# A change to a kernel

A Trainium2 kernel in Tile. Each change is traced through the code before it is run; then its result is given, and at the end why.

## The inputs

From the reference program:

~~~python
D_MODEL = 1024
BATCH = 1
SEQ = 1024
DEPTH = 1
DEC_BATCH = 1
DEC_SEQ = 64
PAST_LEN = 256
CHUNK = 64
CONV_W = 4
FFN_CONV_W = 3
EPS = 1e-6
GDN_HEADS = 8
GDN_DK = 128
GDN_DV = 128
GDN_QK = GDN_HEADS * GDN_DK
GDN_V = GDN_HEADS * GDN_DV
SSD_INNER = 2 * D_MODEL
SSD_HEADDIM = 64
SSD_HEADS = SSD_INNER // SSD_HEADDIM
SSD_STATE = 128
SSD_GROUPS = 8
SSD_BC = SSD_GROUPS * SSD_STATE
D_FF = 2816
CONV_CH = 2 * GDN_QK + GDN_V + SSD_INNER + 2 * SSD_BC
IN_COLS = CONV_CH + GDN_V + SSD_INNER + 2 * GDN_HEADS + SSD_HEADS + 2 * D_MODEL
kernel_name = 'hybrid_gdn_ssd_convffn_stream_step'
_first_inputs = setup_inputs
_narrow_inputs = setup_inputs
~~~

The reference program's inputs, by name, type and shape:

~~~text
x_prompt: float32 [1, 1024, 1024]
x_sample: float32 [1, 64, 1024]
state_conv_mix: float32 [1, 1, 3, 7168]
state_gdn: float32 [1, 1, 8, 128, 128]
state_ssd: float32 [1, 1, 32, 128, 64]
state_conv_ffn: float32 [1, 1, 2, 5632]
c_prompt: float32 [1, 1024]
c_sample: float32 [1, 1024]
w_ada: float32 [1, 1024, 6144]
b_ada: float32 [1, 6144]
w_norm_mix: float32 [1, 1024]
w_in: float32 [1, 1024, 12336]
w_conv_mix: float32 [1, 4, 7168]
b_conv_mix: float32 [1, 7168]
gdn_a_log: float32 [1, 8]
gdn_dt_bias: float32 [1, 8]
gdn_norm: float32 [1, 128]
ssd_a_log: float32 [1, 32]
ssd_dt_bias: float32 [1, 32]
ssd_d: float32 [1, 32]
ssd_norm: float32 [1, 2048]
w_branch_gdn: float32 [1, 1024, 1024]
w_branch_ssd: float32 [1, 2048, 1024]
w_out: float32 [1, 1024, 1024]
w_norm_ffn: float32 [1, 1024]
w_ffn_up: float32 [1, 1024, 5632]
w_ffn_conv: float32 [1, 3, 5632]
b_ffn_conv: float32 [1, 5632]
w_ffn_down: float32 [1, 2816, 1024]
w_norm_final: float32 [1024]
~~~

## The kernel

This version passes the check below. Parts that the changes do not touch are left out, as marked.

~~~python
from contextlib import ExitStack
import concourse.bass as bass
import concourse.tile as tile
from concourse import mybir
F32 = mybir.dt.float32
F32R = mybir.dt.float32r
I32 = mybir.dt.int32
AF = mybir.ActivationFunctionType
ALU = mybir.AluOpType
PSUM = bass.MemoryType.PSUM
DRAM = bass.MemoryType.DRAM
P = 128
TP = 1024
TS = 64
T = TP + TS
NC = 9
TC = NC * P
SEGS = [(0, 364), (364, 728), (728, 1088)]
S0 = TP + 3
CW = S0 + TS
TW = 1156
SEG9 = [(0, 384), (384, 768), (768, 1152)]
KT = 8
LAT = {"pre": 9.5, "dec": 1.6, "dec2": 27.6, "l2": 16.0, "g0": 0.8, "e": 11.0, "kk": 1.0, "solve": 68.0, "inv": 1.8,
       "r": 1.6, "u": 1.7, "s": 2.5, "on": 18.4, "v": 9.0, "e2": 27.6, "s0": 5.6, "d0": 5.0, "w": 6.0, "r1": 2.0, "r2": 2.0}
MAN = {mybir.EngineType.PE}
ORDER = ["KFBFQCFXFxFV", "FKBFQCXFxFV"]
LAST = "BCFXx" + "F" * 9
AHEAD = 3
NH = 8
NG = 8
EPS = 1e-6
NEG = -1e30
Q0, K0, V0, X0, B0, C0, ZG0, ZS0 = 0, 8, 16, 24, 40, 48, 56, 64
def body(tc, I, O):
    nc = tc.nc
    ctx = ExitStack()
    pe, act, dve, pool, sp = nc.tensor, nc.scalar, nc.vector, nc.gpsimd, nc.sync
    cnt = [0]
    def tl(pl, shape, tag, dt=F32, **kw):
        cnt[0] += 1
        return pl.tile(shape, dt, name=f"{tag}_{cnt[0]}", tag=tag, **kw)
    cst = ctx.enter_context(tc.tile_pool(name="cst", bufs=1))
    wp = ctx.enter_context(tc.tile_pool(name="wp", bufs=2))
    pp = ctx.enter_context(tc.tile_pool(name="pp", bufs=1, space=PSUM))
    dr = ctx.enter_context(tc.tile_pool(name="dr", bufs=1, space=DRAM))
    def load(shape, src, tag):
        t = tl(cst, shape, tag)
        sp.dma_start(t, src)
        return t
    ones = tl(cst, [P, P], "ones")
    dve.memset(ones, 1.0)
    def bias_tile(v, tag):
        t = tl(cst, [P, 1], tag)
        dve.memset(t, v)
        return t
    b_eps = bias_tile(EPS, "beps")
    b_eps4 = bias_tile(4 * EPS, "beps4")
    ct = load([P, KT, 2], I["ct"], "ct")
    mod = tl(cst, [P, 48, 2], "mod")
    scil = tl(cst, [P, KT, 2], "scil")
    act.activation(scil, ct, AF.Tanh, scale=0.5)
    dve.scalar_tensor_tensor(out=scil, in0=scil, scalar=1.0, in1=ct, op0=ALU.add, op1=ALU.mult)
    dve.tensor_scalar(out=scil, in0=scil, scalar1=0.5, scalar2=None, op0=ALU.mult)
    def padded_silu(t):
        t = t.rearrange("p (k b) -> p k b", b=32)
        dve.memset(t, 0.0)
        dve.tensor_copy(t[:, :, 0:2], scil)
        return t
    def ada(sc, g, ws, row, tag):
        ps = tl(pp, [P, P], tag)
        for k0 in range(0, KT, 2):
            w = ws()
            sp.dma_start(w, I["wada"][g, :, k0:k0 + 2, :])
            for k in (k0, k0 + 1):
                for j in range(4):
                    pe.matmul(ps[32 * j:32 * j + 32, :], lhsT=sc[:, k, :], rhs=w[:, k - k0, j * P:(j + 1) * P],
                              start=(k == 0), stop=(k == KT - 1))
        act.copy(row, ps)
        pt = tl(pp, [P, P], tag)
        pe.transpose(pt, row, ident)
        dve.tensor_tensor(out=mod[:, 4 * g:4 * g + 4, :], in0=pt.rearrange("p (j b) -> p j b", b=32)[:, :, 0:2],
                          in1=bada[:, 4 * g:4 * g + 4].unsqueeze(2).to_broadcast([P, 4, 2]), op=ALU.add)
    def split(hi, lo, src):
        act.copy(hi, src)
        dve.tensor_tensor(out=lo, in0=src, in1=hi, op=ALU.subtract)
    def load_w(src, nk=KT):
        hi = tl(wp, [P, KT, P], "whi", F32R)
        lo = tl(wp, [P, KT, P], "wlo", F32R)
        for k0 in range(0, nk, 4):
            n = min(4, nk - k0)
            raw = tl(wp, [P, 4, P], "wraw")
            sp.dma_start(raw[:, :n], src[:, k0:k0 + n])
            split(hi[:, k0:k0 + n], lo[:, k0:k0 + n], raw[:, :n])
        return hi, lo
    def first():
        return tc.high_priority(offset=1000)
    nbank = [0]
    def bank(n=364):
        nbank[0] += 1
        tag = ("pj", "gk", "pj", "gs", "sa", "sy")[nbank[0] % 6]
        return tl(pp, [P, n], tag, bufs=2 if tag == "pj" else 1)
    def project(w, x, evac, nk=KT, k_outer=False):
        whi, wlo = w
        pss = [None] * 3
        def mm(si, k):
            s, e = SEGS[si]
            xk = x[k]
            for n, (a, b) in enumerate(((whi, 0), (whi, 1), (wlo, 0))):
                pe.matmul(pss[si][:, :e - s], lhsT=a[:, k, :], rhs=xk[:, b, s:e],
                          start=(k == 0 and n == 0), stop=(k == nk - 1 and n == 2))
        if k_outer:
            for si in range(3):
                pss[si] = bank()
            for k in range(nk):
                for si in range(3):
                    mm(si, k)
            for si, (s, e) in enumerate(SEGS):
                evac(si, s, e, pss[si])
            return
        for si, (s, e) in enumerate(SEGS):
            pss[si] = bank()
            for k in range(nk):
                mm(si, k)
            evac(si, s, e, pss[si])
    def norm_scale(a, wn, g0, p):
        dve.scalar_tensor_tensor(out=a[:, 2 * p:2 * p + 2, :], in0=mod[:, 4 * (g0 + p) + 2:4 * (g0 + p) + 4, :],
                                 scalar=1.0, in1=wn[:, 2 * p:2 * p + 2].unsqueeze(2).to_broadcast([P, 2, 2]),
                                 op0=ALU.add, op1=ALU.mult)
    def rms_act(r, ps):
        act.activation(r, ps, AF.Ln, bias=b_eps, scale=1.0 / 1024)
        act.activation(r, r, AF.Exp, scale=-0.5)
    def rms_scale(r, sq, tag):
        ps = tl(pp, [P, 512], tag)[:, :r.free_size()]
        pe.matmul(ps, lhsT=ones, rhs=sq, start=True, stop=True)
        rms_act(r, ps)
    def norm_mod(dst, t, x, r, a, k, g0, s, e, o):
        sh = mod[:, 4 * (g0 + k // 2) + k % 2, :]
        for b, (c0, c1) in enumerate(((s, min(e, TP)), (max(s, TP), e))):
            if c1 > c0:
                u, sb = t[:, c0 - o:c1 - o], sh[:, b:b + 1]
                dve.scalar_tensor_tensor(out=u, in0=x[:, c0:c1], scalar=a[:, k, b:b + 1], in1=r[:, c0 - o:c1 - o],
                                         op0=ALU.mult, op1=ALU.mult)
                act.activation(dst[:, 0, c0:c1], u, AF.Identity, bias=sb, scale=1.0)
                dve.scalar_tensor_tensor(out=dst[:, 1, c0:c1], in0=u, scalar=sb, in1=dst[:, 0, c0:c1],
                                         op0=ALU.add, op1=ALU.subtract)
    last_tanh = [None]
    def ln_exp_tables():
        inst = act.preload_act_table_set("natural_log_exp_and_others")
        tc.add_manual_dep(inst.ins, last_tanh[0].ins.name,
                          mybir.DependencyInfo(mybir.DependencyClass.NoSync, mybir.DependencyReason.DATA),
                          reason="table set after the last tanh")
    now = [0.0]
    class Task:
        def __init__(self, gen, after, lat):
            self.gen, self.after, self.lat = gen, after, lat
            self.ready, self.done, self.blocked = None, False, False
        def when(self):
            if self.ready is None and all(a.done for a in self.after):
                self.ready = now[0] + self.lat
            return self.ready
    tasks = []
    def spawn(gen, after=(), lat=0.0):
        t = Task(gen, after, lat)
        tasks.append(t)
        return t
    def mm(out, lhsT, rhs, start, stop):
        m, n = lhsT.free_size(), rhs.free_size()
        now[0] += (n / 2400.0 if lhsT.dtype == F32R else max(m, n) / 600.0)
        pe.matmul(out, lhsT=lhsT, rhs=rhs, start=start, stop=stop)
    def tr(out, in_, idn):
        now[0] += 0.107
        pe.transpose(out, in_, idn)
    def need(ok):
        while not ok():
            yield "wait"
    def weave(main):
        live = True
        while True:
            for t in tasks:
                if t.done:
                    continue
                w = t.when()
                if w is not None and w <= now[0]:
# ... lines 185 to 191 left out
                    if not t.blocked:
                        t.ready = now[0] + lat
                        break
            else:
                tasks[:] = [t for t in tasks if not t.done]
                r = "wait"
# ... lines 198 to 202 left out
                if r == "wait":
                    ws = [t.when() for t in tasks if t.when() is not None and not t.blocked]
                    if not ws:
                        if not live:
                            return
                        raise RuntimeError("nothing to do")
                    now[0] = max(now[0], min(ws))
    def project_steps(w, x, evac):
        if isinstance(w, list):
            for si, (s, e) in enumerate(SEGS):
                evac(si, s, e, w[si])
            return
        whi, wlo = w
        for si, (s, e) in enumerate(SEGS):
            ps = tl(pp, [P, 364], "pj", bufs=2)
            for k in range(KT):
                for n, (a, b) in enumerate(((whi, 0), (whi, 1), (wlo, 0))):
                    mm(ps[:, :e - s], a[:, k, :], x[k][:, b, s:e], k == 0 and n == 0, k == KT - 1 and n == 2)
                yield None
            evac(si, s, e, ps)
    RA, RB = 6, 8
    rings, slots, of = [], [0] * RA + [1] * RB, {}
    def ring_tile():
        r = slots.pop(0)
        t = tl(rings[r], [P, 2, T], "op", F32R)
        of[id(t)] = (r, t)
        return t
    def done(ts):
        slots.extend(of.pop(id(t))[0] for t in ts)
    def product(a, b):
        t = ring_tile()
        f = t.bitcast(F32)
        sp.dma_start(f[:, 1, :], a)
        sp.dma_start(f[:, 0, :], b)
        return t, f
    def prep_gdn(k, tmp):
        t, f = product(spill_o[k], spill_z[k])
        for (s, e) in SEGS:
            u = tmp()[:, :e - s]
            dve.tensor_tensor(out=u, in0=f[:, 1, s:e], in1=f[:, 0, s:e], op=ALU.mult)
            split(t[:, 0, s:e], t[:, 1, s:e], u)
        return t
    spill_o = tl(dr, [NH, P, T], "spo")
    spill_y = tl(dr, [16, P, T], "spy")
    spill_g = tl(dr, [16, P, T], "spg")
    spill_z = tl(dr, [24, P, T], "spz")
    with ExitStack() as c1:
        cg = c1.enter_context(ExitStack())
        gp = cg.enter_context(tc.tile_pool(name="gp", bufs=1))
        hp = c1.enter_context(tc.tile_pool(name="hp", bufs=1, side="right"))
        sg = c1.enter_context(tc.tile_pool(name="sg", bufs=1, side="right"))
        c1p = c1.enter_context(tc.tile_pool(name="c1p", bufs=1, side="right"))
        cv = c1.enter_context(tc.tile_pool(name="cv", bufs=1, side="right"))
        hx = [tl(hp, [P, 2, T], f"h{k}", F32R) for k in range(KT)]
        def sgt(tag):
            return tl(sg, [P, TW], tag, bufs=2 if tag == "bm" else 1)
        xs = [tl(gp, [P, TW], "v")[:, 0:T], tl(gp, [P, TW], "q", bufs=2)[:, 0:T]]
        xs += [tl(gp, [P, TC], t)[:, 0:T] for t in ("gi", "E")]
        xs += [sgt(t)[:, 0:T] for t in ("bm", "cm", "x0", "x1")]
        for k in range(KT):
            sp.dma_start(xs[k], I["xT"][k])
        ident = load([P, P], I["ident"], "ident")
        bada = load([P, 48], I["bada"], "bada")
        wnm = load([P, KT], I["wnm"], "wnm")
        wb = [tl(gp, [P, TW], "k", bufs=2) for _ in range(2)] + [tl(gp, [P, 1024], "Ub"), tl(gp, [P, TW], "q", bufs=2)]
        wb += [sgt("bm"), tl(gp, [P, TC], "NU", bufs=2)]
        wb = [w[:, 0:1024].rearrange("p (k c) -> p k c", c=512) for w in wb]
        nwb = [0]
        def next_wb():
            nwb[0] += 1
            return wb[(nwb[0] - 1) % len(wb)]
        sc = padded_silu(tl(sg, [P, 256], "xw", bufs=2))
        r0 = tl(gp, [P, TC], "NU", bufs=2)
        a1 = tl(cst, [P, KT, 2], "a1")
        early_w = []
        with tc.manual_schedule(engines=MAN):
            nps = [tl(pp, [P, 364], t) for t in ("gs", "sa", "sy")]
            for k in range(KT):
                q = tl(cv, [P, 1096], "buf", bufs=2)
                act.activation(q[:, 0:T], xs[k], AF.Square)
                for si, (s, e) in enumerate(SEGS):
                    pe.matmul(nps[si][:, :e - s], lhsT=ones, rhs=q[:, s:e], start=(k == 0), stop=(k == KT - 1))
            for si, (s, e) in enumerate(SEGS):
                rms_act(r0[:, s:e], nps[si][:, :e - s])
            early = [[tl(pp, [P, 364], t, bufs=2 if t == "pj" else 1) for t in tags]
                     for tags in (("pj", "pj", "gk"), ("gs", "sa", "sy"))]
            for p in range(5):
                if p < 4:
                    ada(sc, p, next_wb, tl(gp, [P, P], "r"), "nv")
                    norm_scale(a1, wnm, 0, p)
                if p == 0:
                    early_w += [load_w(I["wsmall"]), load_w(I["win"][K0])]
                    continue
                ks = (2 * p - 2, 2 * p - 1)
                for k in ks:
                    for s, e in SEGS:
                        norm_mod(hx[k], xs[k], xs[k], r0, a1, k, 0, s, e, 0)
                for i in range(2):
                    for k in ks:
                        for si, (s, e) in enumerate(SEGS):
                            whi, wlo = early_w[i]
                            for n, (a, b) in enumerate(((whi, 0), (whi, 1), (wlo, 0))):
                                pe.matmul(early[i][si][:, :e - s], lhsT=a[:, k, :], rhs=hx[k][:, b, s:e],
                                          start=(k == 0 and n == 0), stop=(k == KT - 1 and n == 2))
        def load1(shape, src, tag):
            t = tl(c1p, shape, tag)
            sp.dma_start(t, src)
            return t
        wcv = load1([P, 56, 4], I["wcv"], "wcv")
        bcv = load1([P, 56], I["bcv"], "bcv")
        hist = load1([P, 56, 3], I["hist"], "hist")
        bias40, na = (tl(sg, [P, 256], "xd", bufs=2)[:, 0:40] for _ in range(2))
        sp.dma_start(bias40, I["bias40"].partition_broadcast(P))
        sp.dma_start(na, I["alog40"].partition_broadcast(P))
        act.activation(na, na, AF.Exp)
        dve.tensor_scalar(out=na, in0=na, scalar1=-1.0, scalar2=None, op0=ALU.mult)
        tri = tl(gp, [P, P], "kd", bufs=2)
        sel = tl(gp, [P, P], "kd", bufs=2)
        sp.dma_start(tri, I["tri"])
        sp.dma_start(sel, I["sel"])
        wnf = load([P, KT], I["wnf"], "wnf")
        wfin = load([P, KT], I["wfin"], "wfin")
        gnorm = load([P, 1], I["gnorm"], "gnorm")
        snorm = load([P, 16], I["snorm"], "snorm")
        dskip = load([P, 16], I["dskip"], "dskip")
        ncm = tl(c1p, [P, 56, 6], "ncm")
        dve.tensor_scalar(out=dskip, in0=dskip, scalar1=0.5, scalar2=None, op0=ALU.mult)
        dve.tensor_scalar(out=gnorm, in0=gnorm, scalar1=0.5 * 128.0 ** 0.5, scalar2=None, op0=ALU.mult)
        ngam = tl(c1p, [P, NC, 40], "ngam")
        beta = tl(c1p, [P, NC, 8], "beta")
        nbeta = tl(c1p, [P, NC, 8], "nbeta")
        dt8 = tl(c1p, [P, NC, 32], "dt8")
        ebl = tl(c1p, [P, NC, 40], "ebl")
        el = tl(c1p, [P, NC, 40], "el")
        wj = tl(c1p, [P, NC, 32], "wj")
        neg = tl(c1p, [P, NC, 8], "neg")
        gdr = tl(dr, [40, TC], "gdr")
        zr = tl(gp, [P, TC], "gi")
        def small_steps(w):
            pool.memset(zr[:, T:TC], 0.0)
            yield from project_steps(w, hx, lambda si, s, e, ps: act.copy(zr[:, s:e], ps[:, :e - s]))
        def decays():
            def tmp48(t):
                return t[:, 0:NC * 48].rearrange("p (c k) -> p c k", k=48)
            pz = tl(pp, [P, NC, 48], "n")
            for c in range(NC):
                tr(pz[:, c, :], zr[0:48, c * P:(c + 1) * P], ident[0:48, 0:48])
            zz, s1, s2, s3 = (tmp48(sgt(t)) for t in ("bm", "cm", "x0", "x1"))
            dve.tensor_scalar(out=zz[:, :, 0:8], in0=pz[:, :, 0:8], scalar1=-1.0, scalar2=None, op0=ALU.mult)
            dve.tensor_tensor(out=zz[:, :, 8:48], in0=pz[:, :, 8:48],
                              in1=bias40.unsqueeze(1).to_broadcast([P, NC, 40]), op=ALU.add)
            dve.scalar_tensor_tensor(out=s1, in0=zz, scalar=-1.0, in1=zz, op0=ALU.mult, op1=ALU.max)
            act.activation(s1, s1, AF.Exp, scale=-1.0)
            dve.tensor_scalar(out=s2, in0=s1, scalar1=1.0, scalar2=None, op0=ALU.add)
            act.activation(s3, s2, AF.Ln)
            dve.scalar_tensor_tensor(out=s1, in0=s2, scalar=-1.0, in1=s1, op0=ALU.add, op1=ALU.subtract)
            act.activation(s2, s3, AF.Exp, scale=-1.0)
            dve.tensor_tensor(out=s1, in0=s1, in1=s2, op=ALU.mult)
            dve.tensor_tensor(out=s3, in0=s3, in1=s1, op=ALU.subtract)
            dve.scalar_tensor_tensor(out=zz, in0=zz, scalar=0.0, in1=s3, op0=ALU.max, op1=ALU.add)
            act.activation(beta, zz[:, :, 0:8], AF.Exp, scale=-1.0)
            dve.tensor_scalar(out=nbeta, in0=beta, scalar1=-1.0, scalar2=None, op0=ALU.mult)
            lga = tmp48(tl(gp, [P, TC], "E"))[:, :, 0:40]
            dve.tensor_tensor(out=lga, in0=zz[:, :, 8:48], in1=na.unsqueeze(1).to_broadcast([P, NC, 40]), op=ALU.mult)
            dve.memset(lga[64:128, 8, :], 0.0)
# ... lines 368 to 374 left out
            mm(pg, sel, ngam, True, True)
            act.activation(ebl, pg, AF.Exp, scale=-1.0)
            dve.tensor_tensor(out=el, in0=ngam, in1=pg, op=ALU.subtract)
            act.activation(el, el, AF.Exp)
            dve.scalar_tensor_tensor(out=wj, in0=dt8, scalar=2.0, in1=el[:, :, 8:40], op0=ALU.mult, op1=ALU.mult)
            act.activation(neg, ngam[:, :, 0:8], AF.Exp, scale=-1.0)
            dve.tensor_scalar(out=neg, in0=neg, scalar1=-1.0, scalar2=None, op0=ALU.mult)
            grow = tl(gp, [P, TC], "NU", bufs=2)
            for (s, e), tag in zip(SEG9, ("gk", "gs", "sa")):
                pr = tl(pp, [P, 512], tag)
                for c in range(s // P, e // P):
                    tr(pr[0:40, c * P - s:(c + 1) * P - s], ngam[:, c, :], ident)
                act.copy(grow[0:40, s:e], pr[0:40, :384])
            sp.dma_start(gdr, grow[0:40, :])
        sqs = []
        def sq_free():
            return all(t.done for t in sqs)
        def width(c):
            return P if c < 8 else TS
        def chunk(t, c):
            o = c * P if c < 8 else S0
            return t[:, o:o + P]
        def conv_steps(w, ti, d, ok=lambda: True):
            buf = tl(cv, [P, 1096], "buf", bufs=2)
            pool.memset(buf[:, 0:3], 0.0)
            pool.memset(d[:, CW:TW], 0.0)
            pool.tensor_copy(buf[:, 1027:1030], hist[:, ti, :])
            def evac(si, s, e, ps):
                if si < 2:
                    act.copy(buf[:, 3 + s:3 + e], ps[:, :e - s])
                else:
                    act.copy(buf[:, 3 + s:3 + TP], ps[:, :TP - s])
                    act.copy(buf[:, 1030:1094], ps[:, TP - s:T - s])
# ... lines 408 to 410 left out
                u = d[:, s:e]
                act.activation(u, buf[:, s:e], AF.Identity, bias=bcv[:, ti:ti + 1], scale=wcv[:, ti, 0:1])
                for i in range(1, 4):
                    dve.scalar_tensor_tensor(out=u, in0=buf[:, s + i:e + i], scalar=wcv[:, ti, i:i + 1], in1=u,
                                             op0=ALU.mult, op1=ALU.add)
                act.activation(buf[:, s:e], u, AF.Tanh, scale=0.5)
                dve.scalar_tensor_tensor(out=u, in0=buf[:, s:e], scalar=1.0, in1=u, op0=ALU.add, op1=ALU.mult)
            yield from project_steps(w, hx, evac)
            yield from need(ok)
        def rsqrt_row(buf, eps):
            ps = tl(pp, [P, 364], "n")
            for i in range(3):
                mm(ps[32 * i:32 * i + 32, :], ones[:, 0:32], buf[:, 364 * i:364 * i + 364], True, True)
            rs = buf[0:96, 364:728]
            act.copy(rs, ps[0:96])
# ... lines 426 to 429 left out
            xi, yi = x.bitcast(I32), y.bitcast(I32)
            dve.tensor_scalar(out=x, in0=x, scalar1=eps, scalar2=3e38, op0=ALU.add, op1=ALU.min)
            dve.tensor_scalar(out=yi, in0=xi, scalar1=1, scalar2=None, op0=ALU.logical_shift_right)
            dve.tensor_scalar(out=yi, in0=yi, scalar1=-1, scalar2=0x5f3759df, op0=ALU.mult, op1=ALU.add)
            for _ in range(3):
                dve.tensor_tensor(out=t, in0=y, in1=x, op=ALU.mult)
                dve.scalar_tensor_tensor(out=t, in0=t, scalar=-0.5, in1=y, op0=ALU.mult, op1=ALU.mult)
                dve.scalar_tensor_tensor(out=y, in0=t, scalar=1.5, in1=y, op0=ALU.add, op1=ALU.mult)
            rsd = tl(dr, [CW + 1], "rsd", bufs=2)
            sp.dma_start(rsd.rearrange("(p c) -> p c", c=13), y)
# ... lines 440 to 446 left out
        def l2norm(j, d, sq):
            yield from rsqrt_row(sq, 4 * EPS)
            dve.scalar_tensor_tensor(out=d[:, 0:CW], in0=d[:, 0:CW], scalar=(1.0, 128.0 ** -0.5)[j], in1=sq[:, 0:CW],
                                     op0=ALU.mult, op1=ALU.mult)
        def kq_steps(w, h, j):
            yield from need(lambda: h < 2 or heads[h - 2].scanned)
            d = tl(gp, [P, TW], ("k", "q")[j], bufs=2)
            yield from conv_steps(w, (K0, Q0)[j] + h, d, sq_free)
            sq = tl(cv, [P, 1096], "sq")
            act.activation(sq[:, 0:CW + 1], d[:, 0:CW + 1], AF.Square)
            t = spawn(l2norm(j, d, sq), (), LAT["l2"])
            sqs.append(t)
            if j == 0:
                heads[h].k = d
                spawn(gdn_inverse(h), (t, dec[0]), LAT["g0"])
            else:
                heads[h].q = d
                spawn(gdn_scan(h), (t, dec[0]), LAT["g0"])
        def v_steps(w, h):
            yield from need(lambda: h == 0 or heads[h - 1].norm.done)
            v = tl(gp, [P, TW], "v")
            yield from conv_steps(w, V0 + h, v)
            heads[h].v, heads[h].tv = v, now[0]
        def masked_decay(t, src, col):
            pool.affine_select(out=t, in_=src, pattern=[[0, NC], [1, P]], compare_op=ALU.is_ge, fill=-NEG,
                               base=0, channel_multiplier=-1)
            for c in range(NC):
                act.activation(t[:, c, :], t[:, c, :], AF.Exp, bias=ngam[:, c, col:col + 1], scale=-1.0)
        def chunks(t):
            return t.rearrange("p (c i) -> p c i", i=P)
        def gam_row(t, h):
            sp.dma_start(t, gdr[h, :].rearrange("(c i) -> c i", i=P).partition_broadcast(P))
        def gdn_inverse(h):
            H = heads[h]
            yield from need(lambda: h == 0 or heads[h - 1].V is not None)
            k = H.k
            NU = chunks(tl(gp, [P, TC], "NU", bufs=2))
            gam_row(NU, h)
            masked_decay(NU, NU, h)
            yield LAT["e"]
            for c0 in range(0, NC, 4):
                n = min(4, NC - c0)
                ps = tl(pp, [P, 4, P], ("n", "nv")[c0 // 4 % 2])
                for c in range(c0, c0 + n):
                    mm(ps[:, c - c0], chunk(k, c), chunk(k, c), True, True)
                for c in range(c0, c0 + n):
                    dve.scalar_tensor_tensor(out=NU[:, c, :], in0=ps[:, c - c0, :], scalar=nbeta[:, c, h:h + 1],
                                             in1=NU[:, c, :], op0=ALU.mult, op1=ALU.mult)
                yield LAT["kk"]
            dU = tl(dr, [NC, 4, 32, 32], "dU", bufs=2)
            for b in range(4):
                sp.dma_start(dU[:, b].rearrange("c j i -> j c i"), NU[32 * b:32 * b + 32, :, 32 * b:32 * b + 32])
            U = tl(gp, [P, 1024], "Ub")[0:108].rearrange("p (j i) -> p j i", i=32)
            for g in range(3):
                sp.dma_start(U[36 * g:36 * g + 36], dU.rearrange("c b j i -> (c b) j i"))
            pool.memset(U.rearrange("p j i -> p (j i)")[:, 0:1024:33], 1.0)
            X = tl(gp, [108, 32, 11], "Xb")
            sp.dma_start(X, I["xinit"])
            for i in range(1, 32):
                n = min(i, 11)
                pr = tl(gp, [P, NC * 64], "prod")[0:108]
                prv = pr[:, 0:n * (i + 1)].rearrange("p (c j) -> p c j", j=i + 1)
                dve.tensor_tensor(out=prv, in0=X[:, 0:i + 1, 0:n].rearrange("p j c -> p c j"),
                                  in1=U[:, 0:i + 1, i:i + 1].rearrange("p j o -> p o j").to_broadcast([108, n, i + 1]),
                                  op=ALU.mult)
                dve.tensor_reduce(out=X[:, i, 0:n], in_=prv, axis=mybir.AxisListType.X, op=ALU.add)
            XT = tl(gp, [P, NC * 64], "prod")[0:108, 0:352].rearrange("p (c j) -> p c j", j=32)
            dve.tensor_copy(XT, X.rearrange("p j c -> p c j"))
# ... lines 515 to 517 left out
            dXv = dXT.rearrange("(c b) j i -> c b j i", b=4)
            Tl = tl(gp, [P, NC * 64], "prod").rearrange("p (c i) -> p c i", i=64)
            pool.memset(Tl[0:32, :, 32:64], 0.0)
            for b in range(4):
                sp.dma_start(NU[32 * b:32 * b + 32, :, 32 * b:32 * b + 32], dXv[:, b, 0:32].rearrange("c j i -> j c i"))
            for b, q in ((0, 0), (1, 32), (2, 0)):
                dve.transpose(Tl[32 * b:32 * b + 32, :, q:q + 32], NU[32 * b:32 * b + 32, :, 32 * b:32 * b + 32])
            Y = tl(gp, [P, 1024], "Ub")[:, 0:NC * 64].rearrange("p (c i) -> p c i", i=64)
            yield LAT["solve"]
            ps = tl(pp, [P, NC, 32], "n")
            for c in range(NC):
                for b in (0, 64):
                    mm(ps[b + 32:b + 64, c, :], NU[b:b + 32, c, b + 32:b + 64], Tl[b:b + 32, c, 0:32], True, True)
            for b in (32, 96):
                act.copy(Y[b:b + 32, :, 0:32], ps[b:b + 32])
            yield LAT["inv"]
            ps = tl(pp, [P, NC, 32], "nv")
            for c in range(NC):
                for b in (0, 64):
                    mm(ps[b:b + 32, c, :], Y[b + 32:b + 64, c, 0:32], NU[b + 32:b + 64, c, b + 32:b + 64], True, True)
                mm(ps[32:64, c, :], NU[32:64, c, 32:64], Y[32:64, c, 0:32], True, True)
            for b in (0, 64):
                act.copy(NU[b:b + 32, :, b + 32:b + 64], ps[b:b + 32])
            act.copy(Tl[32:64, :, 0:32], ps[32:64])
            yield LAT["inv"]
            for c0, n in ((0, 8), (8, 1)):
                ps = tl(pp, [P, 8, 64], ("n", "nv")[c0 // 8])
                for c in range(c0, c0 + n):
                    mm(ps[64:128, c - c0, :], NU[0:64, c, 64:128], Tl[0:64, c, :], True, True)
                act.copy(Y[64:128, c0:c0 + n, :], ps[64:128, 0:n])
            yield LAT["inv"]
            for c0, n in ((0, 8), (8, 1)):
                ps = tl(pp, [P, 8, 64], ("n", "nv")[c0 // 8])
                for c in range(c0, c0 + n):
                    mm(ps[0:64, c - c0, :], Y[64:128, c, :], NU[64:128, c, 64:128], True, True)
                act.copy(NU[0:64, c0:c0 + n, 64:128], ps[0:64, 0:n])
            H.V = NU
        def gdn_scan(h):
            H = heads[h]
            yield from need(lambda: h == 0 or heads[h - 1].scanned)
            k, q = H.k, H.q
            gi, E = (chunks(tl(gp, [P, TC], t)) for t in ("gi", "E"))
            gam_row(gi, h)
            masked_decay(E, gi, h)
            act.activation(gi, gi, AF.Exp, scale=-1.0)
            dve.tensor_tensor(out=gi[:, 0:8, :], in0=gi[:, 0:8, :], in1=chunks(q[:, 0:TP]), op=ALU.mult)
            dve.tensor_tensor(out=gi[:, 8, :], in0=gi[:, 8, :], in1=chunk(q, 8), op=ALU.mult)
# ... lines 565 to 576 left out
            s = None
            s8 = tl(gp, [P, P], "s8")
            sp.dma_start(s8, I["sgdn"][h])
            def keys(c):
                ps = tl(pp, [P, 4, P], "gs")
                tr(ps[:, 0, :], chunk(k, c), ident)
                tr(ps[:, 1, :], chunk(v, c), ident)
                kd = tl(gp, [P, P], "kd", bufs=2)
                vt = tl(gp, [P, P], "vt")
                with first():
                    act.mul(kd, ps[:, 0, :], el[:, c, h:h + 1])
                    act.mul(vt, ps[:, 1, :], 0.5)
                return ps, kd, vt
# ... lines 590 to 592 left out
            for c in range(NC):
# ... lines 594 to 598 left out
                if s is not None:
                    mm(ps[0:w, 2, :], chunk(k, c)[:, 0:w], s, True, True)
                    r = tl(gp, [P, P], "r")
                    with first():
                        dve.scalar_tensor_tensor(out=r[0:w], in0=ps[0:w, 2, :], scalar=neg[0:w, c, h:h + 1],
                                                 in1=vt[0:w], op0=ALU.mult, op1=ALU.add)
                    yield LAT["r"]
                mm(ps[0:w, 3, :], V[0:w, c, 0:w], r[0:w], True, True)
                u = tl(gp, [P, P], "r")
                with first():
                    act.mul(u[0:w], ps[0:w, 3, :], beta[0:w, c, h:h + 1])
                yield LAT["u"]
                ps = tl(pp, [P, 4, P], "gk")
                sn = tl(gp, [P, P], "st", bufs=2)
                mm(ps[:, 0, :], kd[0:w], u[0:w], True, True)
                if s is not None:
                    mm(ps[:, 1, 0:w], s, gi[:, c, 0:w], True, False)
                mm(ps[:, 1, 0:w], u[0:w], E[0:w, c, 0:w], s is None, True)
                if s is not None:
                    with first():
                        dve.scalar_tensor_tensor(out=sn, in0=s, scalar=ebl[:, c, h:h + 1], in1=ps[:, 0, :],
                                                 op0=ALU.mult, op1=ALU.add)
                else:
                    dve.tensor_copy(sn, ps[:, 0, :])
                s = sn
# ... lines 624 to 633 left out
        def o_norm(h):
            v = heads[h].v
            yield from need(sq_free)
            sqs.append(heads[h].norm)
            q = tl(cv, [P, 1096], "sq")
            act.activation(q[:, 0:CW + 1], v[:, 0:CW + 1], AF.Square)
            yield LAT["on"]
            yield from rsqrt_row(q, 128 * EPS)
            dve.scalar_tensor_tensor(out=v[:, 0:CW], in0=v[:, 0:CW], scalar=gnorm, in1=q[:, 0:CW],
                                     op0=ALU.mult, op1=ALU.mult)
            sp.dma_start(spill_o[h, :, 0:TP], v[:, 0:TP])
            sp.dma_start(spill_o[h, :, TP:T], v[:, S0:CW])
        early_ops = []
        def prep_early():
            cg.close()
            rings.append(ctx.enter_context(tc.tile_pool(name="ringa", bufs=RA, reuse_waits="tile")))
            for k in range(RA):
                early_ops.append(prep_gdn(k, lambda: tl(cv, [P, 1096], "buf", bufs=2)))
                yield LAT["pre"]
        groups = [Head() for _ in range(NG)]
        def ssd_steps(w, g, n):
            G = groups[g]
            if n == 0:
                yield from need(lambda: dec[0].done and (g < 2 or groups[g - 2].task.done))
                G.t = []
            if n == 1:
                yield from need(lambda: g == 0 or groups[g - 1].task.done)
            a = sgt(("bm", "cm", "x0", "x1")[n])
            yield from conv_steps(w, (B0 + g, C0 + g, X0 + 2 * g, X0 + 2 * g + 1)[n], a)
            G.t.append(a)
            if n == 3:
                G.task = spawn(ssd_mix(g), (dec[0],), LAT["s0"])
        def ssd_mix(g):
            bm, cm, x0, x1 = groups[g].t
            s = None
            h4 = slice(8 + 4 * g, 12 + 4 * g)
            d4 = slice(4 * g, 4 * g + 4)
            def decay(c):
                gi = tl(sg, [P, 4, P], "gi", bufs=2)
                sp.dma_start(gi, gdr[h4, c * P:(c + 1) * P].partition_broadcast(P))
                E = tl(sg, [P, 4, P], "E", bufs=2)
                pool.affine_select(out=E, in_=gi, pattern=[[0, 4], [1, P]], compare_op=ALU.is_ge, fill=-NEG,
                                   base=0, channel_multiplier=-1)
                for a in range(4):
                    act.activation(E[:, a, :], E[:, a, :], AF.Exp, bias=ngam[:, c, 8 + 4 * g + a:9 + 4 * g + a], scale=-1.0)
                if c > 0:
                    act.activation(gi, gi, AF.Exp, scale=-1.0)
                    dve.scalar_tensor_tensor(out=gi, in0=chunk(cm, c).unsqueeze(1).to_broadcast([P, 4, P]),
                                             scalar=0.5, in1=gi, op0=ALU.mult, op1=ALU.mult)
                return gi, E
            def inputs(c, dec_c):
                gi, E = dec_c
                ps = tl(pp, [P, 4, P], "sa")
                w = width(c)
                mm(ps[0:w, 0, 0:w], chunk(bm, c)[:, 0:w], chunk(cm, c)[:, 0:w], True, True)
                for j, t in enumerate((bm, x0, x1)):
                    tr(ps[:, 1 + j, :], chunk(t, c), ident)
                Ec = E[0:w, :, 0:w]
                dve.tensor_tensor(out=Ec, in0=ps[0:w, 0:1, 0:w].to_broadcast([w, 4, w]), in1=Ec, op=ALU.mult)
# ... lines 693 to 707 left out
            for c in range(NC):
# ... lines 709 to 725 left out
                if s is not None:
                    dve.tensor_tensor(out=sn, in0=s, in1=ebl[:, c, h4].unsqueeze(2).to_broadcast([P, 4, 64]),
                                      op=ALU.mult)
                    dve.tensor_tensor(out=sn, in0=pst, in1=sn, op=ALU.add)
                else:
                    dve.tensor_copy(sn, pst)
                s = sn
                yc = tl(sg, [P, 2, P], "yc")
                for j, x in ((0, x0), (1, x1)):
                    dve.scalar_tensor_tensor(out=yc[:, j, 0:w], in0=chunk(x, c)[:, 0:w],
                                             scalar=dskip[:, 2 * g + j:2 * g + j + 1], in1=ps[:, j, 0:w],
                                             op0=ALU.mult, op1=ALU.add)
                sp.dma_start(spill_y[2 * g:2 * g + 2, :, c * P:c * P + w].rearrange("t p i -> p t i"), yc[:, :, 0:w])
                if c < NC - 2:
# ... lines 740 to 742 left out
        def zgate_steps(w, t):
            def evac(si, s, e, ps):
                th = tl(cv, [P, 364], "fz", bufs=2)
                act.activation(th[:, :e - s], ps[:, :e - s], AF.Tanh, scale=0.5)
                with first():
                    dve.scalar_tensor_tensor(out=th[:, :e - s], in0=th[:, :e - s], scalar=1.0, in1=ps[:, :e - s],
                                             op0=ALU.add, op1=ALU.mult)
                sp.dma_start(spill_z[t - ZG0, :, s:e], th[:, :e - s])
            yield from project_steps(w, hx, evac)
        def merge_steps(w, m):
            def evac(si, s, e, ps):
                th = tl(cv, [P, 364], "fz", bufs=2)
                last_tanh[0] = act.activation(th[:, :e - s], ps[:, :e - s], AF.Tanh, scale=0.5)
                sp.dma_start(spill_g[m, :, s:e], th[:, :e - s])
            yield from project_steps(w, hx, evac)
        dec = [None]
        yes = lambda: True
        jobs = [(I["wsmall"], small_steps, (), yes)]
        def win(t, steps, args, ok=yes):
            return (I["win"][t], steps, args, ok)
        def kq_job(i, j):
            return win((K0, Q0)[j] + i, kq_steps, (i, j), lambda: sq_free() and (i < 2 or heads[i - 2].scanned))
        def v_job(i):
            return win(V0 + i, v_steps, (i,), lambda: i == 0 or (heads[i - 1].norm and heads[i - 1].norm.done))
# ... lines 767 to 792 left out
        def main():
            cur, w = jobs.pop(0), early[0]
            first = [jobs.pop(0)]
            while cur:
                nxt = first.pop() if cur[1] is small_steps else pick()
                wn = early[1] if cur[1] is small_steps else load_w(nxt[0]) if nxt else None
                yield from cur[1](w, *cur[2])
                if cur[1] is small_steps:
                    dec[0] = spawn(decays(), (), LAT["dec"])
                cur, w = nxt, wn
# ... lines 803 to 805 left out
    rings.append(ctx.enter_context(tc.tile_pool(name="ringb", bufs=RB, reuse_waits="tile")))
    x1p = ctx.enter_context(tc.tile_pool(name="x1p", bufs=1, side="right", reuse_waits="tile"))
    x1 = [tl(x1p, [P, T], f"x1_{k}") for k in range(KT)]
    with tc.tile_pool(name="op", bufs=2, reuse_waits="tile") as op:
        ptag = [0]
        def ps_any():
            ptag[0] += 1
            return tl(pp, [P, 512], ("n", "nv")[ptag[0] % 2])
        def rsqrt_mean(q, n, eps_t, scale):
            ps = ps_any()
            pe.matmul(ps[:, :n], lhsT=ones, rhs=q[:, :n], start=True, stop=True)
            act.activation(q[:, :n], ps[:, :n], AF.Ln, bias=eps_t, scale=scale)
            act.activation(q[:, :n], q[:, :n], AF.Exp, scale=-0.5)
        def seg_load(src, s, e, tag):
            t = tl(op, [P, 364], tag)
            sp.dma_start(t[:, :e - s], src[:, s:e])
            return t
# ... lines 823 to 842 left out
        def prep_mix(k):
            t = ring_tile()
            for (s, e) in SEGS:
                split(t[:, 0, s:e], t[:, 1, s:e], x1[k][:, s:e])
            return [t]
        side = []
        def step(n=1):
            while side and n:
                try:
                    next(side[0])
                    n -= 1
                except StopIteration:
                    side.pop(0)
        ops = early_ops + [prep_gdn(k, lambda: tl(op, [P, 364], "y0")) for k in range(RA, NH)]
        ln_exp_tables()
        sc = padded_silu(tl(op, [P, 256], "sc", bufs=1))
# ... lines 859 to 861 left out
        def next_ada():
            g = groups.pop(0)
            ada(sc, g, lambda: tl(op, [P, 2, 512], "wada"), tl(op, [P, P], "row", bufs=1), ("n", "nv")[g % 2])
            if g in (4, 5):
                dve.tensor_scalar(out=hgt[:, 4 * g - 16:4 * g - 12, :], in0=mod[:, 4 * g:4 * g + 4, :], scalar1=0.5,
                                  scalar2=None, op0=ALU.mult)
            elif g < 10:
                norm_scale(a2, wnf, 6, g - 6)
# ... lines 870 to 875 left out
                def evac(si, s, e, ps, m=m, pas=pas):
                    n = e - s
                    gt = seg_load(spill_g[m if pas == 0 else 8 + m], s, e, "gt")
                    if pas == 0:
                        dve.scalar_tensor_tensor(out=x1[m][:, s:e], in0=gt[:, :n], scalar=1.0, in1=ps[:, :n],
                                                 op0=ALU.add, op1=ALU.mult)
                    else:
                        dve.scalar_tensor_tensor(out=gt[:, :n], in0=gt[:, :n], scalar=1.0, in1=ps[:, :n],
                                                 op0=ALU.add, op1=ALU.mult)
                        dve.tensor_tensor(out=x1[m][:, s:e], in0=x1[m][:, s:e], in1=gt[:, :n], op=ALU.add)
                    if 0 < m < 7:
                        step()
# ... lines 888 to 919 left out
        for si, (s, e) in enumerate(SEGS):
# ... lines 921 to 926 left out
    with tc.tile_pool(name="fp", bufs=1, reuse_waits="tile") as fp:
# ... lines 928 to 939 left out
            def conv(c0, c1):
                act.activation(acc[:, c0:c1], buf[:, c0:c1], AF.Identity, bias=bfc[:, ti:ti + 1], scale=wfc[:, ti, 0:1])
                for i in range(1, 3):
                    dve.scalar_tensor_tensor(out=acc[:, c0:c1], in0=buf[:, i + c0:i + c1], scalar=wfc[:, ti, i:i + 1],
                                             in1=acc[:, c0:c1], op0=ALU.mult, op1=ALU.add)
                act_fn(acc, buf, c0, c1)
            def evac(si, s, e, ps):
                if si < 2:
                    act.copy(buf[:, 2 + s:2 + e], ps[:, :e - s])
                else:
                    act.copy(buf[:, 2 + s:2 + TP], ps[:, :TP - s])
                    act.copy(buf[:, 1028:1092], ps[:, TP - s:T - s])
                    pool.tensor_copy(ncf[:, ti, 0:2], buf[:, 1024:1026])
                    pool.tensor_copy(ncf[:, ti, 2:4], buf[:, 1090:1092])
                conv(s, e if si < 2 else 1090)
            project(load_w(I["wup"][ti]), h2, evac)
        def down_evac(m, s, e, ps):
            for b, (c0, c1) in enumerate(((s, min(e, TP)), (max(s, TP), e))):
                if c1 > c0:
                    dve.scalar_tensor_tensor(out=x1[m][:, c0:c1], in0=ps[:, c0 - s:c1 - s],
                                             scalar=mod[:, 40 + m, b:b + 1], in1=x1[m][:, c0:c1],
                                             op0=ALU.mult, op1=ALU.add)
        def hidden(k):
            uas = []
            def silu(ua, buf, c0, c1):
                last_tanh[0] = act.activation(buf[:, c0:c1], ua[:, c0:c1], AF.Tanh, scale=0.5)
                dve.scalar_tensor_tensor(out=ua[:, c0:c1], in0=buf[:, c0:c1], scalar=1.0, in1=ua[:, c0:c1],
                                         op0=ALU.add, op1=ALU.mult)
                uas.append(ua)
            up(k, silu)
            t = ring_tile()
            def gate(uv, _, c0, c1):
                for s, e in SEGS:
                    if not c0 <= s < c1:
                        continue
                    f = tl(fp, [P, 364], "f", bufs=2)
                    for o0, o1, d in ((s, min(e, TP), 0), (max(s, TP), e, 2)):
                        if o1 > o0:
                            dve.scalar_tensor_tensor(out=f[:, o0 - s:o1 - s], in0=uas[0][:, o0 + d:o1 + d], scalar=0.5,
                                                     in1=uv[:, o0 + d:o1 + d], op0=ALU.mult, op1=ALU.mult)
                    split(t[:, 0, s:e], t[:, 1, s:e], f[:, :e - s])
            up(22 + k, gate)
            return t
        fs, k0 = [hidden(0), hidden(1)], 0
# ... lines 984 to 993 left out
        def last_w(m0):
            t = ring_tile()
            for j in range(2):
                raw = tl(wp, [P, 4, P], "wraw")
                sp.dma_start(raw, I["wdown"][m0 + j, :, k0:k0 + 4, :])
                hi, lo = (t[:, b, 512 * j:512 * j + 512].rearrange("p (k c) -> p k c", c=P) for b in range(2))
                split(hi, lo, raw)
                wts.append((hi, lo))
# ... lines 1002 to 1009 left out
        def scaled(m, s, e, r):
            y = x1[m][:, s:e]
            dve.scalar_tensor_tensor(out=y, in0=y, scalar=wfin[:, m:m + 1], in1=r[:, :e - s], op0=ALU.mult,
                                     op1=ALU.mult)
            sp.dma_start(O["y"][m, :, s:e], y)
# ... lines 1015 to 1021 left out
                    def mms(k, m):
                        for i, (a, b) in enumerate(((0, 0), (0, 1), (1, 0))):
                            pe.matmul(pss[m - m0][:, :n], lhsT=wts[m][a][:, k, :], rhs=fs[k][:, b, s:e],
                                      start=(k == 0 and i == 0), stop=(k == 3 and i == 2))
# ... lines 1026 to 1047 left out
def layout(i):
# ... lines 1049 to 1052 left out
    def rows(a):
        return a.reshape(-1, P).T
    def wt(w):
        k, m = w.shape
        return w.reshape(k // P, P, m // P, P).transpose(2, 1, 0, 3)
    def chans(a):
        return a.reshape(a.shape[0], -1, P).transpose(2, 1, 0)
    win = g["w_in"][0]
# ... lines 1061 to 1063 left out
    d = {
        "ident": np.eye(P, dtype=np.float32),
        "tri": np.triu(np.ones((P, P), np.float32)),
        "xinit": np.tile(np.eye(32, 33, dtype=np.float32).reshape(1, 32, 3, 11).transpose(2, 0, 1, 3), (1, 36, 1, 1))
# ... lines 1068 to 1099 left out
OUTS = {"y": (KT, P, T), "cmix": (P, 56, 6), "cffn": (P, 44, 4), "gdn_p": (NH, P, P), "gdn_s": (NH, P, P),
        "ssd_p": (NG, P, 4, 64), "ssd_s": (NG, P, 4, 64)}
def unlayout(o):
    import numpy as np
    y = o["y"].reshape(1024, T).T
    cm = o["cmix"].transpose(2, 1, 0).reshape(6, -1)
    cf = o["cffn"].transpose(2, 1, 0).reshape(4, -1)
    def ssd(a):
        return a.transpose(0, 2, 1, 3).reshape(1, 1, 32, P, 64)
    r = (y[None, :TP], y[None, TP:], cm[None, None, 0:3], o["gdn_p"][None, None], ssd(o["ssd_p"]), cf[None, None, 0:2],
         cm[None, None, 3:6], o["gdn_s"][None, None], ssd(o["ssd_s"]), cf[None, None, 2:4])
    return tuple(np.ascontiguousarray(a) for a in r)
def kernel(**inputs):
    import concourse.bacc as bacc
    from concourse.bass_utils import run_bass_kernel_spmd
    nc = bacc.Bacc("TRN2", target_bir_lowering=False, num_devices=1)
    arrays = {f"in_{k}": v for k, v in layout(inputs).items()}
    I = {k[3:]: nc.dram_tensor(k, v.shape, mybir.dt.from_np(v.dtype), kind="ExternalInput").ap()
         for k, v in arrays.items()}
    O = {k: nc.dram_tensor(f"out_{k}", s, F32, kind="ExternalOutput").ap() for k, s in OUTS.items()}
    with tile.TileContext(nc) as tc:
        body(tc, I, O)
    r = run_bass_kernel_spmd(nc, [arrays], core_ids=[0])
    return unlayout({k: r.results[0][f"out_{k}"] for k in OUTS})
~~~

## The check

Each version is built for the chip and then run in the instruction-level simulator with its race detector on. The run must end, and the outputs must be finite and agree with the reference within bounds. A version can fail by a data race, a semaphore race, a deadlock, NaN or inf, wrong values, a read of memory that it has not written, or a refusal by the build. The simulator fills memory that was never written with NaN and refuses most reads of bytes that still belong to an earlier tile. Tile gives a tile its slot at its first write; tiles of one tag take their slots in the order in which the code first writes them, while other ready work may be reordered; a deadlock over slots is found when the kernel is built.

## Change 1, to the kernel above

~~~diff
--- before.py
+++ after.py
@@ -59,7 +59,7 @@
     ct = load([P, KT, 2], I["ct"], "ct")
     mod = tl(cst, [P, 48, 2], "mod")
     scil = tl(cst, [P, KT, 2], "scil")
-    act.activation(scil, ct, AF.Tanh, scale=0.5)
+    tanh_c = act.activation(scil, ct, AF.Tanh, scale=0.5)
     dve.scalar_tensor_tensor(out=scil, in0=scil, scalar=1.0, in1=ct, op0=ALU.add, op1=ALU.mult)
     dve.tensor_scalar(out=scil, in0=scil, scalar1=0.5, scalar2=None, op0=ALU.mult)
     def padded_silu(t):
@@ -70,8 +70,11 @@
     def ada(sc, g, ws, row, tag):
         ps = tl(pp, [P, P], tag)
         for k0 in range(0, KT, 2):
-            w = ws()
-            sp.dma_start(w, I["wada"][g, :, k0:k0 + 2, :])
+            if isinstance(ws, list):
+                w = ws[k0 // 2]
+            else:
+                w = ws()
+                sp.dma_start(w, I["wada"][g, :, k0:k0 + 2, :])
             for k in (k0, k0 + 1):
                 for j in range(4):
                     pe.matmul(ps[32 * j:32 * j + 32, :], lhsT=sc[:, k, :], rhs=w[:, k - k0, j * P:(j + 1) * P],
@@ -259,48 +262,60 @@
         xs = [tl(gp, [P, TW], "v")[:, 0:T], tl(gp, [P, TW], "q", bufs=2)[:, 0:T]]
         xs += [tl(gp, [P, TC], t)[:, 0:T] for t in ("gi", "E")]
         xs += [sgt(t)[:, 0:T] for t in ("bm", "cm", "x0", "x1")]
+        def ada_w(p):
+            ws = [hx[2 * p + i // 2][:, i % 2, 0:1024].rearrange("p (k c) -> p k c", c=512) for i in range(4)]
+            for i, w in enumerate(ws):
+                sp.dma_start(w, I["wada"][p, :, 2 * i:2 * i + 2, :].bitcast(F32R))
+            return [w.bitcast(F32) for w in ws]
+        aw = [ada_w(0)]
         for k in range(KT):
             sp.dma_start(xs[k], I["xT"][k])
-        ident = load([P, P], I["ident"], "ident")
-        bada = load([P, 48], I["bada"], "bada")
-        wnm = load([P, KT], I["wnm"], "wnm")
-        wb = [tl(gp, [P, TW], "k", bufs=2) for _ in range(2)] + [tl(gp, [P, 1024], "Ub"), tl(gp, [P, TW], "q", bufs=2)]
-        wb += [sgt("bm"), tl(gp, [P, TC], "NU", bufs=2)]
-        wb = [w[:, 0:1024].rearrange("p (k c) -> p k c", c=512) for w in wb]
-        nwb = [0]
-        def next_wb():
-            nwb[0] += 1
-            return wb[(nwb[0] - 1) % len(wb)]
+            if k == 1:
+                ident = load([P, P], I["ident"], "ident")
+                bada = load([P, 48], I["bada"], "bada")
+                wnm = load([P, KT], I["wnm"], "wnm")
+        early_w = []
+        for src in (I["wsmall"], I["win"][K0]):
+            raw = tl(gp, [P, TW], "k", bufs=2)[:, 0:1024].rearrange("p (k c) -> p k c", c=P)
+            sp.dma_start(raw, src)
+            hi, lo = (tl(wp, [P, KT, P], t, F32R) for t in ("whi", "wlo"))
+            early_w.append((raw, hi, lo))
+        aw += [ada_w(p) for p in range(1, 4)]
         sc = padded_silu(tl(sg, [P, 256], "xw", bufs=2))
+        inst = act.preload_act_table_set("natural_log_exp_and_others")
+        tc.add_manual_dep(inst.ins, tanh_c.ins.name,
+                          mybir.DependencyInfo(mybir.DependencyClass.NoSync, mybir.DependencyReason.DATA),
+                          reason="table set after the tanh")
         r0 = tl(gp, [P, TC], "NU", bufs=2)
         a1 = tl(cst, [P, KT, 2], "a1")
-        early_w = []
+        def ada_h(p):
+            ada(sc, p, aw[p], tl(gp, [P, P], "r"), "nv")
+            norm_scale(a1, wnm, 0, p)
         with tc.manual_schedule(engines=MAN):
+            ada_h(0)
             nps = [tl(pp, [P, 364], t) for t in ("gs", "sa", "sy")]
-            for k in range(KT):
-                q = tl(cv, [P, 1096], "buf", bufs=2)
-                act.activation(q[:, 0:T], xs[k], AF.Square)
+            for k in range(0, KT, 2):
+                q = [tl(cv, [P, 1096], "buf", bufs=2)[:, 0:T] for _ in range(2)]
+                for i in range(2):
+                    act.activation(q[i], xs[k + i], AF.Square)
+                dve.tensor_tensor(out=q[0], in0=q[0], in1=q[1], op=ALU.add)
                 for si, (s, e) in enumerate(SEGS):
-                    pe.matmul(nps[si][:, :e - s], lhsT=ones, rhs=q[:, s:e], start=(k == 0), stop=(k == KT - 1))
+                    pe.matmul(nps[si][:, :e - s], lhsT=ones, rhs=q[0][:, s:e], start=(k == 0), stop=(k == KT - 2))
             for si, (s, e) in enumerate(SEGS):
                 rms_act(r0[:, s:e], nps[si][:, :e - s])
+            for raw, hi, lo in early_w:
+                for k in (0, 4):
+                    split(hi[:, k:k + 4], lo[:, k:k + 4], raw[:, k:k + 4])
             early = [[tl(pp, [P, 364], t, bufs=2 if t == "pj" else 1) for t in tags]
                      for tags in (("pj", "pj", "gk"), ("gs", "sa", "sy"))]
-            for p in range(5):
-                if p < 4:
-                    ada(sc, p, next_wb, tl(gp, [P, P], "r"), "nv")
-                    norm_scale(a1, wnm, 0, p)
-                if p == 0:
-                    early_w += [load_w(I["wsmall"]), load_w(I["win"][K0])]
-                    continue
-                ks = (2 * p - 2, 2 * p - 1)
-                for k in ks:
-                    for s, e in SEGS:
-                        norm_mod(hx[k], xs[k], xs[k], r0, a1, k, 0, s, e, 0)
-                for i in range(2):
-                    for k in ks:
+            for p in range(4):
+                for k in (2 * p, 2 * p + 1):
+                    norm_mod(hx[k], xs[k], xs[k], r0, a1, k, 0, 0, T, 0)
+                if p < 3:
+                    ada_h(p + 1)
+                for i, (_, whi, wlo) in enumerate(early_w):
+                    for k in (2 * p, 2 * p + 1):
                         for si, (s, e) in enumerate(SEGS):
-                            whi, wlo = early_w[i]
                             for n, (a, b) in enumerate(((whi, 0), (whi, 1), (wlo, 0))):
                                 pe.matmul(early[i][si][:, :e - s], lhsT=a[:, k, :], rhs=hx[k][:, b, s:e],
                                           start=(k == 0 and n == 0), stop=(k == KT - 1 and n == 2))
~~~

### Trace

1. The hunks, in order.
   - `tanh_c = act.activation(scil, ct, AF.Tanh, scale=0.5)`: only names the instruction.
   - `ada`: a list `ws` supplies ready tiles `ws[k0 // 2]` and skips the DMA.
   - `ada_w(p)`: new DMAs on `sp` into views of `hx[2p]` and `hx[2p+1]` (pool `hp`, F32R, [P, 2, 1088]). It returns F32 views.
   - `wb`/`next_wb` are removed, with their use of tags `k`, `Ub`, `q`, `bm` and `NU`. `ident`, `bada` and `wnm` are loaded after `xs[1]`.
   - `early_w`: whole weights go into two `k` tiles, and `whi`/`wlo` (bufs 2) are split later. `wraw` is not used here.
   - A table preload is placed after `tanh_c`, with a manual NoSync edge.
   - Manual block: `ada_h(0)` comes first, squares go in pairs with a DVE add into PSUM `gs`, `sa`, `sy`, then the splits, then four rounds of `norm_mod` over 0..T, `ada_h(p + 1)` and the early matmuls.

2. Indices of `ada_w`. `hx[2 * p + i // 2][:, i % 2, 0:1024]` gives, for p=0, i=0..3: hx[0] plane 0, hx[0] plane 1, hx[1] plane 0, hx[1] plane 1. For p=3 it gives hx[6] and hx[7], and KT=8 holds those. Each view is 1024 = 2×512, matching `I["wada"][p, :, 2 * i:2 * i + 2, :]`. In `ada`, k0=0,2,4,6 picks `ws[0..3]`, and `w[:, k - k0, j * P:(j + 1) * P]` stays within 512. Shapes and contents match.

3. Is the new DMA legal on its queue? The line is `sp.dma_start(w, I["wada"][p, :, 2 * i:2 * i + 2, :].bitcast(F32R))`. The destination `w` is a slice of `hx[k]`, created with `F32R`, and the bitcast back to F32 comes only in `return [w.bitcast(F32) for w in ws]`, after the DMA. So the DMA itself has an F32R destination and an F32R-viewed source.
   The Trainium skill's page "DMA: Bandwidth & Descriptors" states that a cast during DMA is only for the GpSimd queue, that a float32r source is read as float32, and that a float32r destination therefore always counts as a cast. It also says this split is enforced at build time. Viewing the source as F32R does not help, since that source is taken as float32 and the destination stays float32r. `sp` is the hardware path.

4. Does any other printed line issue such a DMA on `sp`? `product` makes a ring tile in F32R, then `f = t.bitcast(F32)` and `sp.dma_start(f[:, 1, :], a)`: the destination is float32. `load_w` loads `raw` in F32 and lets `split` write the F32R tiles by engines. `last_w` also loads an F32 `raw`. Each of these has a float32 destination, so none contradicts step 3. The finding stands: the first `ada_w(0)` call meets the restriction while the kernel is being traced.

5. Ordering on `hx`, if the build went on. At p=0, `norm_mod` writes hx[0] and hx[1] after `ada_h(0)` has read them. Then `ada_h(1)` reads hx[2] and hx[3], and the p=1 trip overwrites those. At p=3, hx[6] and hx[7] were read by `ada_h(3)` in trip p=2. Each overwrite follows its read in program order and both go through the same tiles, so Tile makes the write wait.

6. `mod` and `a1` before use. Trip p reads `sh = mod[:, 4p + k % 2, :]` and `a[:, k, b]` for k=2p and 2p+1. `ada_h(p)` writes mod rows 4p..4p+3 and a1 rows 2p, 2p+1. `ada_h(0)` precedes the loop and `ada_h(3)` is in trip 2. Nothing is read unwritten.

7. The pair sums. Trips are k=0,2,4,6. `q` takes both `buf` slots, [P, 1096] cut to 1088. `q[0]` is squared first, then `q[1]`, which is slot order. The add writes `q[0]` in place elementwise. The matmul has start at k=0 and stop at k=6 = KT-2, the last trip, so eight squares are summed. No cycle arises.

8. PSUM. `ada` takes `nv` twice: the matmul tile is read by `act.copy(row, ps)` before `pt` is first written. On PE the order is ada 0, the sums, then the early groups. `early[1]` takes `gs`, `sa` and `sy` only after `rms_act` reads them, and `rms_act` needs no later PE work. `ada_h(p + 1)` in between uses only `nv`, which no early group holds. No deadlock follows.

9. `norm_mod(..., 0, 0, T, 0)`: b=0 covers 0..1024 and b=1 covers 1024..1088. `u` is `xs[k]` in place with the same elements, and `r0` is written over 0..1088 by three segments. The bounds hold.

10. Could slots of `k` or `whi` jam? Both `raw` tiles take the two `k` slots and are last read by the splits. `whi`/`wlo` get two tiles each with bufs=2, and later `load_w` calls in `main` follow the early matmuls in code. They free in time. With `wb` gone, `NU` holds only `r0` here and `bm` only `xs[4]`, so pressure falls.

11. The preload follows the form of `ln_exp_tables`: an instruction, the named predecessor and a NoSync edge, both on ACT. `tanh_c` is created earlier, so the edge points forward. `padded_silu` runs no ACT function. This closes on `tc.add_manual_dep(inst.ins, tanh_c.ins.name,`.

12. Moved loads: `ident`, `bada` and `wnm` are assigned at k == 1, before any `ada` or `norm_scale` call. `next_ada` still passes a lambda, so it takes the old branch.

13. Weighing. The arithmetic, slots, banks and order all close. What remains is step 3: a hardware-queue DMA whose destination is F32R, which the stated rule treats as a cast and permits only from GpSimd. It does not depend on any schedule and is met while building. The forecast is a refusal by the build. The residual doubt is whether the builder accepts two F32R views as equal types.

Verdict before the run: the build refuses it (chance of passing: 14 in 100).

### Result

The version was refused by the build.

~~~text
ValueError: only gpsimd can initiate dmas that cast (dtypes that differ, or float32r to float32r), but attempted to cast in_=AP(tensor=DRamTensorHandle(name='in_wada', shape=VecI64([12, 128, 8, 512]), dtype=dt.float32r, base_partition=0, manual_sbuf_range=None, manual_base_name=None, donated_from=None), offset=0, ap=[[4096, 128], [512, 2], [1, 512]], const_val=None, runtime_checks=(), dep_tracking_offset=None) to out=AP(tensor=Tile(name='h0_11_98', shape=VecI64([128, 2, 1088]), dtype=dt.float32r, base_partition=0, manual_sbuf_range=None, manual_base_name=None, donated_from=None), offset=0, ap=[[2176, 128], [512, 2], [1, 512]], const_val=None, runtime_checks=(), dep_tracking_offset=None)
  line 1136, in kernel: body(tc, I, O)
  line 270, in body: aw = [ada_w(0)]
  line 268, in ada_w: sp.dma_start(w, I["wada"][p, :, 2 * i:2 * i + 2, :].bitcast(F32R))
~~~

## Trying a fix

Step 3 found this fault: the message's `out` is `h0_11_98`, that is `hx[0]`, and its `in_` is `in_wada`, both `float32r`, on `sp`. The change's `.bitcast(F32R)` line set it off; the repair needs float32 on both sides, as in `product`.

~~~diff
--- before.py
+++ after.py
@@ -264,8 +264,9 @@
         xs += [sgt(t)[:, 0:T] for t in ("bm", "cm", "x0", "x1")]
         def ada_w(p):
-            ws = [hx[2 * p + i // 2][:, i % 2, 0:1024].rearrange("p (k c) -> p k c", c=512) for i in range(4)]
+            ws = [hx[2 * p + i // 2].bitcast(F32)[:, i % 2, 0:1024].rearrange("p (k c) -> p k c", c=512)
+                  for i in range(4)]
             for i, w in enumerate(ws):
-                sp.dma_start(w, I["wada"][p, :, 2 * i:2 * i + 2, :].bitcast(F32R))
-            return [w.bitcast(F32) for w in ws]
+                sp.dma_start(w, I["wada"][p, :, 2 * i:2 * i + 2, :])
+            return ws
         aw = [ada_w(0)]
         for k in range(KT):
~~~

Both sides of the sixteen `ada_w` copies become float32, so nothing casts, and `ada` multiplies float32 views. Before any F32R matmul reads `hx[k]`, `norm_mod` rewrites both planes over all 1088 columns as F32R. The risk is a second fault that the build refusal hid, in the table preload, the scheduling or the left-out lines; the bitcast follows the form in `product`, so a pass is likely. Chance of passing: 83 in 100.

The patched version was refused by the build.

~~~text
DOES NOT COMPILE: [INTERNAL_ERROR] [NCC_INLA001] Unhandled exception with message: === BIR verification failed ===
Reason: Instruction output is consumed by FP32r matmult I-305 but is not rounded to FP32r
Instruction: I-114
Opcode: DMACopy
Instruction Source: (DMACopy: I-114)Source Kernel "kernel:"File "kernel.py",line 269
Output index: 0
Argument AP:
Access Pattern: [[2176,128],[1,1024]]
Offset: 0
Memory Location: {h0_11_98}@SB<0,159712>(128x8704)#Internal DebugInfo: <h0_11_98||[128, 2, 1088]>
[cut]
~~~

### A second try, on top of the first

The first fault is gone; the float32 copies meet another rule. The refusal names DMACopy I-114, the copy of 1024 columns into `h0_11_98`, `hx[0]`, as unrounded input of FP32r matmult I-305; the rest is cut. `norm_mod` does rewrite those bytes, but in two writes, 0..1024 and 1024..1088, and the early matmul of segment 728..1088 straddles both. `product` also copies float32 into F32R tiles and passes, yet its `split` writes whole segments. So the verifier likely does not credit those two writes. The change's sharing of one tile for weights and `hx`, now with float32 copies, sets it off. This repair separates the two tensors: float32 tiles under the same tags `h0` to `h7` keep the early copies without extra space.

~~~diff
--- before.py
+++ after.py
@@ -257,5 +257,4 @@
         c1p = c1.enter_context(tc.tile_pool(name="c1p", bufs=1, side="right"))
         cv = c1.enter_context(tc.tile_pool(name="cv", bufs=1, side="right"))
-        hx = [tl(hp, [P, 2, T], f"h{k}", F32R) for k in range(KT)]
         def sgt(tag):
             return tl(sg, [P, TW], tag, bufs=2 if tag == "bm" else 1)
@@ -264,6 +263,6 @@
         xs += [sgt(t)[:, 0:T] for t in ("bm", "cm", "x0", "x1")]
         def ada_w(p):
-            ws = [hx[2 * p + i // 2].bitcast(F32)[:, i % 2, 0:1024].rearrange("p (k c) -> p k c", c=512)
-                  for i in range(4)]
+            ts = [tl(hp, [P, 2, T], f"h{2 * p + j}") for j in range(2)]
+            ws = [ts[i // 2][:, i % 2, 0:1024].rearrange("p (k c) -> p k c", c=512) for i in range(4)]
             for i, w in enumerate(ws):
                 sp.dma_start(w, I["wada"][p, :, 2 * i:2 * i + 2, :])
@@ -283,4 +282,5 @@
             early_w.append((raw, hi, lo))
         aw += [ada_w(p) for p in range(1, 4)]
+        hx = [tl(hp, [P, 2, T], f"h{k}", F32R) for k in range(KT)]
         sc = padded_silu(tl(sg, [P, 256], "xw", bufs=2))
         inst = act.preload_act_table_set("natural_log_exp_and_others")
~~~

No float32 copy writes the tensors that FP32r matmuls read any more. Each tag has one slot: the weight tile takes it first, and `norm_mod` waits until `ada_h(p)`, earlier in PE order, has read it, so no cycle forms. Sizes are equal, so space does not grow. What remains is a verifier that judges by address rather than by tensor, or a later fault in the simulator. Chance of passing: 82 in 100.

The patched version passed the check.

The pass confirms that float32 copies into separate tiles satisfy both build rules; the patched version was not run on a chip. The single-covering-write reading stays untested. The patch cures the fault for the check and keeps the early copies; `hx[k]` now waits for its whole weight tile. The second try moves the same bytes into the slots of the same tags; what differs is the tensor that the copies name, and the wait. "No float32 copy writes the tensors that FP32r matmuls read any more" holds for `hx` only: `product` still copies float32 into F32R tiles, though the calls that multiply those tiles are left out. The `split` credited to `product` is in `prep_gdn`. The 1024 columns of the named copy are rewritten by one write, 0..1024; it is the matmul's segment 728..1088 that takes two, and the message does not show which segment I-305 reads.

## Why change 1 failed

One build rule refused change 1, and a second refused the first try. The Trainium skill's page "DMA: Bandwidth & Descriptors" gives the first: only GpSimd may start a DMA that casts, and a float32r source is read as float32, so a float32r destination always casts. Equal dtypes do not help, and the later `return [w.bitcast(F32) for w in ws]` comes after the DMA.

The second showed once the copies were float32: here the output of a float32 copy from the kernel input `in_wada`, which the verifier takes as consumed by an FP32r matmul, must be rounded to FP32r. How it credits later overwrites is not settled by these runs.

Before the change, `next_wb` gave `ada` float32 tiles of other tags, and engines alone wrote `hx`. Separate tensors under the tags `h0` to `h7` give `ada` float32 tiles again and leave `hx` to the engines.

On a chip. The build refuses this version, so no program exists and nothing reaches a chip.

The trace in hindsight. The forecast of a build refusal was right. Step 3 decided it, by the float32r rule applied to `w` before its later bitcast, and step 4 rightly named the float32 destinations elsewhere. The result settles step 13's doubt about "two F32R views as equal types": they are refused.

The trace did not see the second rule. Step 4's precedent, `product`, made the bitcast look sufficient, and the first try showed that for `hx` it is not.

Step 5 argues from overwrites within the same tiles; in the patched version the wait comes from the slot instead. The lines of steps 6 to 12 were kept, and the patched version passed with them. Step 10's "They free in time" rests partly on `pick`, whose definition is not printed.

To carry over. When a change turns a compute tile into a DMA landing place, check the destination's dtype at the `dma_start` itself: a float32r destination counts as a cast, even from a float32r view, and only gpsimd may issue it. A float32 view of the same tile may still be refused where FP32r matmuls read that tile; a separate float32 tile under the same tag passed here.
